# A change to a kernel

A Trainium2 kernel in Tile. Each change is traced through the code before it is run; then its result is given, and at the end why.

## The inputs

From the reference program:

~~~python
D_MODEL = 2048
BATCH = 1
SEQ = 256
DEPTH = 2
GRID_W = 64
CTX_LEN = 256
N_MIXERS = 3
EXPAND = 2
D_BRANCH = EXPAND * D_MODEL
FNET_GROUPS = 16
FNET_GROUP_DIM = D_BRANCH // FNET_GROUPS
ATTN_HEAD_DIM = 64
ATTN_Q_HEADS = D_BRANCH // ATTN_HEAD_DIM
ATTN_KV_HEADS = 8
ATTN_GROUP = ATTN_Q_HEADS // ATTN_KV_HEADS
WINDOW = 128
ATTN_BLOCK = 128
ROPE_BASE = 10000.0
GMLP_CHUNK = 128
GMLP_GROUPS = 16
GMLP_GROUP_DIM = D_BRANCH // GMLP_GROUPS
EPS = 1e-6
NEG_INF = -1e30
kernel_name = 'hybrid_fnet_swa_gmlp_prefix_dit'
_drawn_inputs = setup_inputs
def setup_inputs(seed: int = 0) -> dict:
    key = jax.random.key(seed)
    ks = jax.random.split(key, 18)
    n_of = [len(range(m, DEPTH, N_MIXERS)) for m in range(N_MIXERS)]
    kvw2 = 2 * ATTN_KV_HEADS * ATTN_HEAD_DIM
    def nrm(k, shape, s):
        return jax.random.normal(k, shape, jnp.float32) * s
    return {
        'x': nrm(ks[0], (BATCH, SEQ, D_MODEL), 1.0),
        'c': nrm(ks[1], (BATCH, D_MODEL), 1.0),
        'ctx': nrm(ks[2], (BATCH, CTX_LEN, D_MODEL), 1.0),
        'c_ctx': nrm(ks[3], (D_MODEL,), 1.0),
        'norm_g': 1.0 + nrm(ks[4], (DEPTH, D_MODEL), 0.02),
        'ada_w': nrm(ks[5], (DEPTH, D_MODEL, 3 * D_MODEL), 0.5 * D_MODEL ** -0.5),
        'ada_b': nrm(ks[6], (DEPTH, 3 * D_MODEL), 0.02),
        'w_out': nrm(ks[7], (DEPTH, D_BRANCH, D_MODEL), D_BRANCH ** -0.5),
        'fnet_w_in': nrm(ks[8], (n_of[0], D_MODEL, 2 * D_BRANCH), D_MODEL ** -0.5),
        'fnet_w_mix': nrm(ks[9], (n_of[0], FNET_GROUPS, FNET_GROUP_DIM, FNET_GROUP_DIM), FNET_GROUP_DIM ** -0.5),
        'attn_w_in': nrm(ks[10], (n_of[1], D_MODEL, 2 * D_BRANCH + kvw2), D_MODEL ** -0.5),
        'attn_sink': nrm(ks[11], (n_of[1], ATTN_Q_HEADS), 0.5),
        'gmlp_w_in': nrm(ks[12], (n_of[2], D_MODEL, 3 * D_BRANCH), D_MODEL ** -0.5),
        'gmlp_w_s': nrm(ks[13], (n_of[2], GMLP_GROUPS, GMLP_CHUNK, GMLP_CHUNK), GMLP_CHUNK ** -0.5),
        'gmlp_b_s': 1.0 + nrm(ks[14], (n_of[2], GMLP_GROUPS, GMLP_CHUNK), 0.02),
        'gmlp_ln_g': 1.0 + nrm(ks[15], (n_of[2], D_BRANCH), 0.02),
        'gmlp_ln_b': nrm(ks[16], (n_of[2], D_BRANCH), 0.02),
        'final_g': 1.0 + nrm(ks[17], (D_MODEL,), 0.02),
    }
def setup_inputs(seed=0):
    import zlib
    import numpy as np
    out = dict(_drawn_inputs(seed))
    spreads = {}
    factors = {'ctx': 4.084, 'norm_g': 8.0, 'ada_b': 4.499, 'attn_sink': 8.0, 'final_g': 2.823}
    for name, (base, spread) in spreads.items():
        noise = np.random.default_rng([zlib.crc32(name.encode()), seed]).standard_normal(out[name].shape)
        drawn = base * np.exp(spread * noise) if base else spread * noise
        out[name] = __import__('jax').numpy.asarray(drawn.astype(out[name].dtype))
    for name, factor in factors.items():
        out[name] = (out[name] * factor).astype(out[name].dtype)
    return out
~~~

## The kernel

This version passes the check below. Parts that the changes do not touch are left out, as marked.

~~~python
from contextlib import ExitStack, contextmanager, nullcontext
import numpy as np
import concourse.bass as bass
import concourse.tile as tile
from concourse import mybir
from concourse._compat import with_exitstack
from concourse.masks import make_identity
F32 = mybir.dt.float32
F32R = mybir.dt.float32r
F16 = mybir.dt.float16
AF = mybir.ActivationFunctionType
ALU = mybir.AluOpType
AX = mybir.AxisListType
P = 128
D = 2048
KT = D // P
DB = 4096
NB = DB // P
N = 256
G = 16
GD = 256
EPS = 1e-6
PS = 32768.0
# ... lines 24 to 26 left out
def tile_dit(ctx: ExitStack, tc: tile.TileContext, a: dict, out: bass.AP):
    nc = tc.nc
    V, S, PE, GP = nc.vector, nc.scalar, nc.tensor, nc.gpsimd
    const = ctx.enter_context(tc.tile_pool(name="const", bufs=1))
    rawp = ctx.enter_context(tc.tile_pool(name="raw", bufs=3))
    wsp = ctx.enter_context(tc.tile_pool(name="ws", bufs=6))
    actp = ctx.enter_context(tc.tile_pool(name="act", bufs=33))
    pp = ctx.enter_context(tc.tile_pool(name="ps", bufs=8, space=bass.MemoryType.PSUM))
    dram = ctx.enter_context(tc.tile_pool(name="dram", bufs=1, space=bass.MemoryType.DRAM))
    def psum():
        return pp.tile([P, 512], F32, tag="ps", name="ps")
    def raw(src, q=None):
        t = rawp.tile([P, D], F32, tag="raw", name="raw")
        n = src.shape[-1]
        last_dma[0] = (q or nc.sync).dma_start(t[:, :n], src).ins
        return t
    last_dma = [None]
    def act(dt=F32):
        return actp.tile([P, 512], dt, tag="act", name="act")
    def cload(name, shape, q=None, pool=const):
        t = pool.tile(shape, F32, tag=name, name=name)
        (q or nc.gpsimd).dma_start(t, a[name])
        return t
    last_cast, last_sub = [None], [None]
    def split(h, l, src, eng=V):
        last_cast[0] = S.copy(h, src).ins
        last_sub[0] = eng.tensor_tensor(l, src, h.bitcast(F32), op=ALU.subtract).ins
    def half_split(t, i):
        h = wsp.tile([P, 1024], F32R, tag="ws", name="wh")
        l = wsp.tile([P, 1024], F32R, tag="ws", name="wl")
        split(h, l, t[:, i * 1024 : (i + 1) * 1024])
        return h, l
    def tiny(dt=F32, n=1, tag="tn"):
        return adap.tile([P, n], dt, tag=tag, name="tn", bufs=12 if tag == "tn" else 3)
    def squares(t, c):
        for i in range(2):
            junk = actp.tile([P, 1024], BF16, tag="act", name="sq")
            S.activation(junk, t[:, i * 1024 : i * 1024 + 1024], AF.Square, accum_out=nrm[:, c % 4 * 2 + i : c % 4 * 2 + i + 1])
        return as_b(nrm[:, c % 4 * 2 : c % 4 * 2 + 2])
    def as_b(src):
        b = tiny(BF16, src.shape[-1], f"tb{src.shape[-1]}")
        S.copy(b, src)
        return b
    def all_sum(b):
        o = psum()
        n = b.shape[-1]
        for i in range(n):
            PE.matmul(o[:, 0:1], onesb, b[:, i : i + 1], start=i == 0, stop=i == n - 1)
        return o[:, 0:1]
    def bits(dst, src, *ops):
        ops = [(c, op) for op, c in ops] + [(None, None)]
        kw = dict(op0=ops[0][1])
        if ops[1][1] is not None:
            kw["op1"] = ops[1][1]
        V.tensor_scalar(dst, src, ops[0][0], ops[1][0], **kw)
    def up_by(e, base):
        s = tiny()
        V.tensor_scalar(s.bitcast(I32), e, -1.0, base, op0=ALU.mult, op1=ALU.add)
        V.tensor_scalar(s.bitcast(I32), s.bitcast(I32), 23, None, op0=ALU.logical_shift_left)
        return s
    def exponent(o, n):
        s, x = tiny(), tiny(I32)
        V.tensor_scalar(s, o, 2.0**-96, None, op0=ALU.max)
        V.tensor_scalar(x, s.bitcast(I32), n, None, op0=ALU.logical_shift_right)
        return x
    def weight_scale(b, ea):
        x, up, dn = tiny(I32), tiny(), tiny()
        V.tensor_scalar(x, all_sum(b).bitcast(I32), 24, 23, op0=ALU.logical_shift_right, op1=ALU.logical_shift_left)
        V.tensor_scalar(up.bitcast(I32), x, -1.0, 204.0 * 2**23, op0=ALU.mult, op1=ALU.add)
        V.tensor_scalar(dn.bitcast(I32), x, ea, 2.0**23, op0=ALU.add, op1=ALU.max)
        return up, dn
    def col_sum(cols):
        t = tiny()
        V.tensor_reduce(t, cols, axis=AX.X, op=ALU.add)
        return as_b(t)
    def sum_scale(b):
        s, x, up = tiny(), tiny(I32), tiny()
        V.tensor_scalar(s, all_sum(b), 2.0**-70, None, op0=ALU.max)
        V.tensor_scalar(x, s.bitcast(I32), 24, 23, op0=ALU.logical_shift_right, op1=ALU.logical_shift_left)
        V.tensor_scalar(up.bitcast(I32), x, -1.0, 204.0 * 2**23, op0=ALU.mult, op1=ALU.add)
        return x, up
    def split16(t, i, up):
        w = wsp.tile([P, 2, 1024], F16, tag="ws", name="wf")
        src = t[:, i * 1024 : (i + 1) * 1024]
        last_cast[0] = S.activation(w[:, 0], src, AF.Copy, scale=up).ins
        last_sub[0] = V.scalar_tensor_tensor(w[:, 1], src, up, w[:, 0], op0=ALU.mult, op1=ALU.subtract).ins
        return w[:, 0], w[:, 1]
    def ws_split(t):
        return [half_split(t, i) for i in range(2)]
    def mm3(o, wh, wl, xh, xl, start, stop):
        PE.matmul(o, wh, xh, start=start, stop=False)
        PE.matmul(o, wh, xl, start=False, stop=False)
        return PE.matmul(o, wl, xh, start=False, stop=stop).ins
    def rsqrt(pool, src, w, tag, ahead=None, high=None):
        v = pool.tile([P, w], F32, tag=tag + "v", name=tag + "v")
        t = pool.tile([P, w], F32, tag=tag + "s", name=tag + "s")
        r = pool.tile([P, w], F32, tag=tag + "r", name=tag + "r")
# ... lines 124 to 135 left out
    ident = const.tile([P, P], F32, name="ident")
    make_identity(nc, ident)
    ones = const.tile([P, 1], F32, name="ones")
    GP.memset(ones, 1.0)
    mhalf, pow_end = const.tile([P, 4], F32, name="mhalf"), [None]
    GP.memset(mhalf, -0.5)
    def bcast_rows(r4, dst):
        o = psum()
        for t in range(4):
            PE.matmul(o[:, t * P : (t + 1) * P], r4[:, t : t + 1].broadcast_to([P, P]), ident, start=True, stop=True)
        S.copy(dst, o)
    gs0 = const.tile([P, KT, 2], F32, name="gs0")
    sh0 = const.tile([P, KT, 2], F32, name="sh0")
    gt0 = const.tile([P, KT, 2], F32, name="gt0")
    gs1 = const.tile([P, KT, 2], F32, name="gs1")
    sh1 = const.tile([P, KT, 2], F32, name="sh1")
    gt1 = const.tile([P, KT, 1], F32, name="gt1")
# ... lines 153 to 156 left out
    fold_end = [None]
    def load_uh(g, kh, ld=raw, *until):
        return ld(a["wu"][g, kh], *until)[:, : 8 * 2 * 127].rearrange("p (k s c) -> p k s c", k=8, s=2)
    def fold_uh(v, g, kh):
        m = wsp.tile([P, 8, 127], F32, tag="ws", name="wm")
        fold_end[0] = V.tensor_tensor(m, v[:, :, 0, :], v[:, :, 1, :], op=ALU.subtract).ins
        if g < 2:
            t = wsp.tile([P, 8, 127], F32, tag="ws", name="wp")
# ... lines 165 to 172 left out
    def split_part(nm, t):
        l = wfp.tile([P, 8, 127], F32R, tag="wf", name=f"w{nm}l")
        h = wfp.tile([P, 8, 127], F32R, tag="wf", name=f"w{nm}h")
        split(h, l, t)
        return h, l
    def split_uh(v, m):
        return {"m": split_part("m", m), "p": split_part("p", v)}
    lay0 = ctx.enter_context(ExitStack())
    adap = lay0.enter_context(tc.tile_pool(name="ada", bufs=1))
    r_bc = adap.tile([P, 512], F32, name="r_bc")
    c32 = adap.tile([P, KT, 32], F32, name="c32")
    onesb = adap.tile([P, P], BF16, name="onesb")
    GP.memset(onesb, 1.0)
    nrm = adap.tile([P, 42], F32, name="nrm")
# ... lines 187 to 192 left out
    sx = sta.enter_context(tc.tile_pool(name="sx", reuse_waits="tile", bufs=1))
    with tc.tile_pool(name="st", reuse_waits="tile", bufs=1, side="right") as st:
        xn = [sx.tile([P, D], F32, name=f"xn{t}") for t in range(4)]
        for t in range(4):
            nc.sync.dma_start(xn[t], a["x2"][t * P : (t + 1) * P, :])
        ss = st.tile([P, 4], F32, name="ss")
        rr = st.tile([P, 4], F32, name="rr")
        f0 = st.tile([P, KT, 2], F32, name="f0")
        sh16 = st.tile([P, KT, 2], F32, name="sh16")
        dump = st.tile([P, D], F32, tag="raw2", name="dump", bufs=2)
        sxd = std.enter_context(tc.tile_pool(name="sxd", reuse_waits="tile", bufs=1, side="right"))
        dm = sxd.tile([P, 2, N], F32, name="dm")
        nc.scalar.dma_start(dm, a["dmat"])
        dh = sxd.tile([P, 4, N], F32R, name="dh")
        dl = sxd.tile([P, 4, N], F32R, name="dl")
        for t in range(4):
            S.activation(dump, xn[t], AF.Square, accum_out=ss[:, t : t + 1])
            r1 = rsqrt(st, ss[:, t : t + 1], 1, f"r{t}")
            V.tensor_copy(rr[:, t : t + 1], r1)
# ... lines 212 to 214 left out
        def raw_st(src, until, slots=7, kind=None):
            slot = min([r for r in ring[:slots] if kind in (None, r[0])], key=lambda r: r[1])
            slot[1] = until
            if slot[0] == "raw":
                return raw(src)
            t = (st if slot[0] == "raw2" else sxd).tile([P, D], F32, tag=slot[0], name=slot[0], bufs=2)
            nc.sync.dma_start(t[:, : src.shape[-1]], src)
            return t
        pe_end = [None]
        @contextmanager
        def pe_next():
            with tc.issue_after(pe_end[0]) if pe_end[0] else nullcontext():
                yield
# ... lines 228 to 230 left out
        def ada_tile(i):
            nb, which, kg = i // 8, 1 - i // 4 % 2, i % 4
            t = raw_st(a["awp"][which, nb, kg], i / 2)
            if kg == 0:
                oa[0] = psum()
            for j in range(4):
                with pe_next():
                    r = PE.matmul(oa[0][j * 32 : (j + 1) * 32, :], c32[:, kg * 4 + j, :], t[:, j * 512 : (j + 1) * 512], start=kg == 0, stop=kg == 3)
            pe_end[0] = r.ins
        def ada_rows():
            rows = st.tile([P, 512], F32, tag="rows", name="rows")
            rows_end[0] = S.copy(rows, oa[0]).ins
            return rows
        def ada_fin(nb, which, rows):
            o2 = psum()
            with pe_next():
                for j in range(4):
                    r = PE.transpose(o2[:, j * P : (j + 1) * P], rows[:, j * P : (j + 1) * P], ident)
            pe_end[0] = r.ins
            kq = slice(nb * 4, nb * 4 + 4)
            dst = (sh0, gs0)[which][:, kq, :]
            V.tensor_reduce(dst, o2.rearrange("p (a j s) -> p a s j", a=4, j=4)[:, :, 0:2, :], axis=AX.X, op=ALU.add)
            V.tensor_tensor(dst, dst, adab[:, 0, which, kq], op=ALU.add)
            if which:
                V.scalar_tensor_tensor(dst, dst, 1.0, ng[:, 0, kq], op0=ALU.add, op1=ALU.mult)
        def fix_f0(nb):
            kq = slice(nb * 4, nb * 4 + 4)
            V.tensor_scalar(sh16[:, kq], sh0[:, kq], 16.0, None, op0=ALU.mult)
            V.tensor_tensor(f0[:, kq], f0[:, kq], gs0[:, kq], op=ALU.mult)
            V.tensor_tensor(f0[:, kq], f0[:, kq], sh16[:, kq], op=ALU.add)
            for k in range(nb * 4, nb * 4 + 4):
                h, l = hx[k]
                V.tensor_copy(h[:, :, 0], f0[:, k, :])
                f0_end[0] = V.tensor_tensor(l[:, :, 0], f0[:, k, :], h[:, :, 0].bitcast(F32), op=ALU.subtract).ins
        xs, od = {}, {}
        def x_split(nb, ss_=(0, 1)):
            for s in ss_:
                hl = [wsp.tile([P, 1024], F32R, tag="ws", name=n_) for n_ in ("xh", "xl")]
                for t in range(2):
                    h, l = (w[:, t * 512 : (t + 1) * 512] for w in hl)
                    x = xn[s * 2 + t][:, nb * 512 : (nb + 1) * 512]
                    if nb:
                        split(h, l, x)
                    else:
                        V.tensor_copy(h, x)
                        V.tensor_tensor(l, x, h.bitcast(F32), op=ALU.subtract)
                    xs[nb, s * 2 + t] = (h, l)
        def dft_unit(k, ss_=(0, 1)):
            nb, j = k // 4, k % 4
            if k not in od:
                od[k] = psum()
            q = slice(j * P, (j + 1) * P)
            for s, tt in [(s, tt) for s in ss_ for tt in range(2)]:
                t = s * 2 + tt
                h, l = xs[nb, t]
                with pe_next():
                    r = mm3(od[k][:, s * N : (s + 1) * N], h[:, q], l[:, q], dh[:, t, :], dl[:, t, :], tt == 0, tt == 1)
            pe_end[0] = r
        def evac_dft(k):
            o = od.pop(k)
            r = act()
            S.copy(r, o)
            V.tensor_copy(f0[:, k, :], o[:, 0::N])
            hx.append(r)
        scale_end, scale_act = [None], [None]
        def scale_hx(k):
            r = hx[k]
            h, l = act(F32R), act(F32R)
            for s in range(2):
                q = slice(s * N, (s + 1) * N)
                scale_act[0] = S.activation(h[:, q], r[:, q], AF.Copy, scale=gs0[:, k, s : s + 1]).ins
                scale_end[0] = V.scalar_tensor_tensor(l[:, q], r[:, q], gs0[:, k, s : s + 1], h[:, q].bitcast(F32), op0=ALU.mult, op1=ALU.subtract).ins
            hx[k] = (h.rearrange("p (s j) -> p s j", s=2), l.rearrange("p (s j) -> p s j", s=2))
# ... lines 304 to 320 left out
        def sp_step(k):
            if k == 0:
                ou[0]["s"] = psum()[0:32, 0:260].rearrange("p (s j) -> p s j", s=2)
            h, l = hx[k]
            q = slice(k * 32, (k + 1) * 32)
            return mm3(ou[0]["s"], sph[:, q], spl[:, q], h[:, :, 0:130], l[:, :, 0:130], k == 0, k == KT - 1)
# ... lines 327 to 333 left out
        def fill_pe(n):
            for _ in range(n):
                g, nm, k = fill.pop(0)
                with pe_next():
                    r = sp_step(k) if nm == "s" else u_step(g, nm, k)
            pe_end[0] = r
        raws, pend = {}, []
        units = {2: (4, 5, 6), 3: (7, 8), 4: (9, 10, 11), 5: (12, 13), 6: (14, 15)}
        fills = {7: (8, 4)}
        def opening_step(p):
# ... lines 344 to 348 left out
            if p in (2, 4):
                x_split(p // 2 + 1, (0,))
            us_ = units.get(p, ())
            fl = fills.get(p, (4, 4))
            if p < 2:
                for k in range(4):
# ... lines 355 to 364 left out
            if p == 5:
                with pe_next():
                    bcast_rows(rr, r_bc)
            if pend:
                ada_fin(*pend.pop())
            ada_tile(2 * p)
            ada_tile(2 * p + 1)
            if p in uload:
                raws[uload[p]] = load_uh(*uload[p], raw_st, uhold[uload[p]], 5 if p == 7 else 7)
            if p % 2:
                pend.append((nb, which, ada_rows()))
            if us_:
                for k in us_:
# ... lines 378 to 391 left out
        wfp = us.enter_context(tc.tile_pool(name="wfp", reuse_waits="tile", bufs=8))
# ... lines 393 to 403 left out
        ua = us.enter_context(tc.tile_pool(name="ua", reuse_waits="tile", bufs=2))
        m_end = [None] * 3
        def load_m(g):
            m = ua.tile([P, 2, GD], F32, tag="m", name="m", bufs=1)
            nc.scalar.dma_start(m, a["wm"][g])
            mt = wsp.tile([P, 2, GD], F32, tag="ws", name="mt")
            lr = ua.tile([P, 2, GD], F32R, tag="ml", name="ml")
            mh = ua.tile([P, 2, GD], F32R, tag="mh", name="mh")
# ... lines 412 to 423 left out
            pqh = ua.tile([P, 512], F32R, tag="pqh", name="pqh")
            pql = ua.tile([P, 512], F32R, tag="pql", name="pql")
            split(pqh, pql, o)
            sp = ua.tile([96, GD], F32R, tag="sp", name="sp")
# ... lines 428 to 430 left out
        cst = ua.tile([P, 4, P], F32, name="cst", bufs=1)
        nc.scalar.dma_start(cst, a["cst"])
        ch = ua.tile([P, 4, P], F32R, name="ch", bufs=1)
        cl = ua.tile([P, 4, P], F32R, name="cl", bufs=1)
        mk = cload("mk", [96, G], nc.scalar, adap)
        wsr = wsp.tile([P, 512], F32, tag="ws", name="wsr")
        nc.scalar.dma_start(wsr, a["wsp"])
        ada_fin(*pend.pop())
        fix_f0(1)
        with tc.issue_after(rows_end[0]), tc.issue_after(f0_end[0]):
# ... lines 441 to 449 left out
        spw = wsp.tile([P, 1024], F32R, tag="ws", name="spw")
# ... lines 451 to 483 left out
        def split_ws(nm, t):
            l = wsp.tile([P, 8, 127], F32R, tag="ws", name=f"w{nm}l")
            h = wsp.tile([P, 8, 127], F32R, tag="ws", name=f"w{nm}h")
            split(h, l, t)
            return h, l
        def fold_2(kh, nm):
            v = v2[kh]
            if nm == "p":
                V.tensor_tensor(v[:, :, 0, :], v[:, :, 0, :], v[:, :, 1, :], op=ALU.add)
                return
            m = wsp.tile([P, 8, 127], F32, tag="ws", name="wm")
            fold_end[0] = V.tensor_tensor(m, v[:, :, 0, :], v[:, :, 1, :], op=ALU.subtract).ins
            return m
# ... lines 497 to 530 left out
        rows = ada_rows()
        for kh in range(2):
            wu[2][kh]["p"] = split_part("p", v2[kh][:, :, 0, :])
        fill_pe(4)
        ada_fin(3, 0, rows)
        fix_f0(3)
        fill_pe(len(fill))
    fd = [dram.tile([P, 512], F32, name=f"fd{b}") for b in range(NB)]
    up = us.enter_context(tc.tile_pool(name="up", reuse_waits="tile", bufs=2))
# ... lines 540 to 542 left out
    def after_evac(g):
        with tc.issue_after(evacs[g][0]), tc.issue_after(evacs[g][1]):
            yield
    asp = up.tile([96, 2, 130], F32R, name="asp", bufs=1)
    ea = adap.tile([P, 1], F32, name="ea")
    def h_bound():
        m = adap.tile([P, 2], F32, name="hm")
        V.tensor_reduce(m[:, 0:1], gs0.rearrange("p k s -> p (k s)"), axis=AX.X, op=ALU.max, apply_absolute_value=True)
        V.tensor_reduce(m[:, 1:2], sh0.rearrange("p k s -> p (k s)"), axis=AX.X, op=ALU.max, apply_absolute_value=True)
        V.scalar_tensor_tensor(m[:, 0:1], m[:, 0:1], 46.0, m[:, 1:2], op0=ALU.mult, op1=ALU.add)
        return as_b(m[:, 0:1])
    def h_scale(b):
        x = exponent(all_sum(b), 23)
        V.tensor_scalar(ea, x, -91.0, 2.0**23, op0=ALU.add, op1=ALU.mult)
        up = up_by(x, 268.0)
        for t in (gs0, sh0):
            V.tensor_scalar(t, t, up, None, op0=ALU.mult)
    for g in range(G):
        for j in {13: (8, 9), 14: (10, 11)}.get(g, (g - 5,) if 5 <= g < 13 else ()):
            t = up.tile([P, 1024], F32, name="pz", tag="pz", bufs=1)
            src = a["wz0"][j // 2] if j < 8 else a["wz"][j // 2 - 4]
            with tc.issue_after(evacs[g - 2][0]):
                nc.sync.dma_start(t, src[:, j % 2 * 1024 : j % 2 * 1024 + 1024])
                S.activation(t, t, AF.Square, accum_out=nrm[:, 30 + j : 31 + j])
        if g == 13:
            with tc.issue_after(evacs[g - 2][1]), tc.issue_after(evacs[g - 2][0]):
# ... lines 569 to 575 left out
        if g == 3:
            with tc.issue_after(f0_end[0]):
                f3 = [fold_uh(load_uh(g, kh), g, kh) for kh in range(2)]
            w = [split_uh(*f3[0]), {"m": split_part("m", f3[1][1])}]
            with tc.issue_after(ft_end[0]), tc.issue_after(ft_end[2]):
                w[1]["p"] = split_part("p", f3[1][0])
            mix1 = ft_end[0]
        elif g == 4:
            w = []
            for kh in range(2):
                with tc.issue_after((mix0, mix1)[kh]):
                    v, m = fold_uh(load_uh(g, kh), g, kh)
                    w.append({"m": split_part("m", m)})
                    if kh == 0:
                        w[0]["p"] = split_part("p", v)
        elif g > 4:
            with tc.issue_after(evacs[g - 2][1]):
                f3 = [fold_uh(load_uh(g, kh), g, kh) for kh in range(2)]
            w = [{"m": split_part("m", f3[0][1])}]
            v = f3[1][0]
        else:
            w = wu[g]
        if g == 0:
            am = []
            for i in range(2):
                mh = up.tile([P, 2, P], F32R, name=f"mh{i}", bufs=1)
                ml = up.tile([P, 2, P], F32R, name=f"ml{i}", bufs=1)
# ... lines 603 to 617 left out
        def part(xs, ks=range(KT)):
            for nm, c0, c1 in xs:
                if nm not in oa:
                    oa[nm] = psum()[0:127, 0 : 2 * (c1 - c0)].rearrange("p (s j) -> p s j", s=2)
            for k in ks:
                for nm, c0, c1 in xs:
                    wh, wl = w[k // 8][nm]
                    h, l = hx[k]
                    r = mm3(oa[nm], wh[:, k % 8, :], wl[:, k % 8, :], h[:, :, c0:c1], l[:, :, c0:c1], k == 0, k == KT - 1)
            return r
# ... lines 628 to 648 left out
        ph = up.tile([127, 2, 130], F32R, tag="aph", name="aph")
        pl = up.tile([127, 2, 130], F32R, tag="apl", name="apl")
        split(ph, pl, oa["p"])
        evacs.append((last_cast[0], last_sub[0]))
        def mix(g=g, mh=mh, ml=ml, ph=ph, pl=pl, pqh=pqh, pql=pql, sp=sp):
            for db in range(2):
# ... lines 655 to 663 left out
                gsb = up.tile([P, 2, P], F32, tag="gsb", name="gsb")
                S.copy(gsb, gv)
                ft = up.tile([P, 2, N], F32, tag="ft", name="ft")
# ... lines 667 to 670 left out
                ft_end[2] = S.copy(ft[:, :, 128:129], gcv[:, :, 128:129]).ins
                (nc.gpsimd if 0 < g < G - 2 else nc.scalar).dma_start(fd[g * 2 + db], ft.rearrange("p s j -> p (s j)"))
        if g == G - 1:
            mix()
    us.close()
    def ada_done(i):
        layer, which, dst = ((0, 2, gt0), (1, 1, gs1), (1, 0, sh1), (1, 2, gt1))[i]
        ns = dst.shape[-1]
        V.tensor_tensor(dst, acc[:, i, 0, :, 0:ns], acc[:, i, 1, :, 0:ns], op=ALU.add)
        V.tensor_tensor(dst, dst, adab[:, layer, which, :, 0:ns], op=ALU.add)
        if (layer, which) == (1, 1):
            V.scalar_tensor_tensor(dst, dst, 1.0, ng[:, 1], op0=ALU.add, op1=ALU.mult)
    def ada_jobs():
        for pieces in ((0,), (1, 2, 3)):
            for kh in range(2):
                cb = adap.tile([P, 2, 1024], F32, tag="cb", name="cb")
                with tc.issue_after(hs_end[2]):
                    nc.gpsimd.dma_start(cb, a["crow"][:, kh].broadcast_to([P, 2, 1024]))
                with tc.issue_after(hs_end[1]):
                    S.activation(cb, cb, AF.Silu)
                order = [(i, fg) for i in pieces for fg in range(8)]
                if kh == 1 and len(pieces) == 3:
                    thirds = [(3, fg) for fg in range(8)]
                    order = order[:4] + [o for pair in zip(order[4:12], thirds) for o in pair] + order[12:16]
                if True:
                    for i, fg in order:
                        for f in range(2):
                            q = slice(f * 1024, f * 1024 + 1024)
                            if f == 0 and not out0[0]:
                                wf = adat.tile([P, 1024], F32, tag="zr", name="zr", bufs=2)
                                nc.sync.dma_start(wf, a["adw"][i, kh, fg][:, q])
                            elif not out0[0]:
                                wf = wsp.tile([P, 1024], F32, tag="ws", name="wa")
                                nc.sync.dma_start(wf, a["adw"][i, kh, fg][:, q])
                            else:
                                if f == 0:
                                    w = raw(a["adw"][i, kh, fg])
                                wf = w[:, q]
                            for s in range(2 if i < 3 else 1):
                                V.tensor_tensor_reduce(junk if s == 0 and i < 3 else wf, wf, cb[:, s], 1.0, 0.0, ALU.mult, ALU.add, acc[:, i, kh, fg * 2 + f, s : s + 1])
                        if kh == 1 and fg == 7:
                            ada_done(i)
                        yield
# ... lines 714 to 716 left out
    ada = ada_jobs()
    adat = lay0.enter_context(tc.tile_pool(name="adat", bufs=1))
    junk = adat.tile([P, 1024], F32, name="junk")
    acc = adat.tile([P, 4, 2, KT, 2], F32, name="acc")
    scn = adat.tile([P, 100], F32, name="scn")
    ysc = nrm[:, 8:16]
    scans, pend = iter(range(64)), []
    def scan_sums():
        while pend:
            t, j = pend.pop(0)
            S.activation(t, t, AF.Square, accum_out=scn[:, j : j + 1])
    def scan_loads(n):
        for j in [next(scans) for _ in range(n)]:
            for q in range(2):
                t = act()
                c = (j % 2 * 2 + q) * 512
                nc.gpsimd.dma_start(t, a["wo0"][j // 32, j % 32 // 2][:, c : c + 512])
                pend.append((t, j * 2 + q - 64 * (j >= 36)))
    def keep(dst, src):
        V.tensor_copy(dst, src)
        return dst
    def half_sum(sw):
        return [col_sum(scn[:, sw * 8 : sw * 8 + 64])] + [col_sum(scn[:, 72:100])] * (sw == 0)
    def half_scale(sw, sums_):
        x, up = sum_scale(sums_[0])
        if sw == 0:
            xy, uy = sum_scale(sums_[1])
            keep(ysc[:, 0:1].bitcast(I32), xy)
            keep(ysc[:, 1:2], uy)
        up_ = keep(ysc[:, 2 + 3 * sw : 3 + 3 * sw], up)
        both, dn = ysc[:, 3 + 3 * sw : 4 + 3 * sw], ysc[:, 4 + 3 * sw : 5 + 3 * sw]
        V.tensor_tensor(both, up_, ysc[:, 1:2], op=ALU.mult)
        V.tensor_scalar(dn.bitcast(I32), x, ysc[:, 0:1].bitcast(I32), -27.0 * 2**23, op0=ALU.add, op1=ALU.add)
        return up_, both, dn
    with tc.tile_pool(name="yp", reuse_waits="tile", bufs=32) as ypool:
        ys = []
        for b in range(NB):
            y = ypool.tile([P, 512], F32, tag="y", name="y")
            ys.append(y)
        hs = []
        hs_end = [None] * 3
        def make_hs(k):
            xt = act()
            hs_end[2] = nc.gpsimd.dma_start(xt, a["xT"][:, k, :]).ins
            hl = actp.tile([P, 1024], F16, tag="act", name="act")
            h, l = hl[:, 0:512], hl[:, 512:1024]
# ... lines 763 to 769 left out
            hs.append((h, l))
        yy, osc, ysq = {}, [], {}
        def y_split0(i):
            for j in range(2):
                k = i % 16 * 2 + j
                if k < 28:
                    if i < 16:
                        t = (ypool if k else actp).tile([P, 1024], F16, tag="y" if k else "act", name="y")
# ... lines 778 to 781 left out
                else:
                    h, l, up = act(F32R), act(F32R), osc[i // 16][1]
                last_cast[0] = S.activation(h, ys[k], AF.Copy, scale=up).ins
                last_sub[0] = V.scalar_tensor_tensor(l, ys[k], up, h if k < 28 else h.bitcast(F32), op0=ALU.mult, op1=ALU.subtract).ins
                yy[i, j] = (h, l)
        if True:
            def z_out(b, o, dn):
                y = ys[b]
                z = act()
                S.activation(z, o, AF.Silu, scale=dn)
                V.tensor_tensor(y, y, z, op=ALU.mult)
                if b < 28:
                    ysq[b] = z
                for i in [i for i in ysq if i < b]:
                    S.activation(ysq.pop(i), ys[i], AF.Square, accum_out=scn[:, 72 + i : 73 + i])
                if b >= 4:
                    with tc.issue_after(hs_end[0]) if b < 8 else nullcontext():
                        for _ in range(0 if b in (12, 20) else 1):
                            next(ada)
            zt, sc, sb = {}, {}, {4 + i: as_b(nrm[:, 38 + 2 * i : 40 + 2 * i]) for i in range(2)}
            def z_load(b):
                if b < NB:
                    zt[b] = raw(a["wz"][b - 4])
                    if b > 5:
                        sb[b] = squares(zt[b], b)
# ... lines 807 to 824 left out
            for b in range(4):
                with tc.issue_after(last_dma[0]):
                    nc.sync.dma_start(ys[b], fd[b])
            for b in range(4):
                z_out(b, o4[b], dn4)
            z_load(5)
            for b in range(4, NB):
                t, (up_, dn_) = zt.pop(b), sc.pop(b)
                w = [split16(t, i, up_) for i in range(2)]
                z_load(b + 2)
                with tc.issue_after(last_dma[0]):
                    nc.sync.dma_start(ys[b], fd[b])
                o = psum()
                for k in range(KT):
# ... lines 839 to 852 left out
                    q = slice((k % 8) * P, (k % 8 + 1) * P)
                    r = mm3(o, wh[:, q], wl[:, q], hs[k][0], hs[k][1], k == 0, k == KT - 1)
                z_out(b, o, dn_)
                scan_sums()
                scan_loads(1 + b % 2 if b < 28 else 0)
            out0[0] = True
        x1, sqs = [], []
        def evac0(k, o):
            t = xin.pop(0)
            t2 = act()
            for s in range(2):
                q = slice(s * N, (s + 1) * N)
                V.scalar_tensor_tensor(t[:, q], o[:, q], gt0[:, k, s : s + 1], t[:, q], op0=ALU.mult, op1=ALU.add)
                if k >= 14:
                    sq_end[0] = S.activation(t2[:, q], t[:, q], AF.Square).ins
            x1.append(t)
            if k < 14:
                S.activation(t2, t, AF.Square)
            if 0 < k < 13:
                V.tensor_tensor(sqs[0], sqs[0], t2, op=ALU.add)
            else:
                sqs.append(t2)
        def row_sums(i):
            for t in range(4):
                st_end[0] = PE.matmul(sums[i // 2][:, (i % 2 * 4 + t) * 64 : (i % 2 * 4 + t + 1) * 64], sqs[i][:, t * P : (t + 1) * P], ones.broadcast_to([P, 64]), start=True, stop=True).ins
# ... lines 878 to 881 left out
        for i in range(32):
            sw, kg = i // 16, i % 16
            if kg == 0:
                o = [psum() for _ in range(8)]
            wr = raw(a["wo0"][sw, kg])
            w = [split16(wr, j, osc[sw][0]) for j in range(2)] if kg < 14 else ws_split(wr)
            if sw == 0:
                scan_sums()
                scan_loads({0: 3, 3: 3, 6: 1, 7: 1, 8: 1, 9: 1, 10: 3, 12: 3}.get(i, 2) if i < 14 else 0)
            if i == 14:
                osc.append(half_scale(1, half_sum(1)))
            if kg == 14:
                q = gt0[:, sw * 8 : sw * 8 + 8].rearrange("p k s -> p (k s)")
                V.tensor_scalar(q, q, osc[sw][2], None, op0=ALU.mult)
            if i in range(1, 31):
                y_split0(i + 1)
# ... lines 898 to 900 left out
            if kg >= 12:
                for k in range(sw * 8 + (kg - 12) * 2, sw * 8 + (kg - 12) * 2 + 2):
                    t = act()
                    nc.gpsimd.dma_start(t, a["xT"][:, k, :])
                    xin.append(t)
            with tc.issue_after(last_sub[0]) if i < 2 or 11 < i < 19 else nullcontext():
                for _ in range(ada_rate.get(i, 1)):
                    next(ada)
            edge = kg in (0, 15)
            for j, b in [(j, b) for b in range(8) for j in range(2)] if edge else [(j, b) for j in range(2) for b in range(8)]:
# ... lines 911 to 919 left out
                if kg == 15 and j == 1:
                    evac0(sw * 8 + b, o[b])
    x1d = dram.tile([2, P, D], F32, name="x1d")
    gated = dram.tile([1, D], F32, name="gated")
    def x1_turn(tb, c):
        o = psum()
        for j in range(4):
            PE.transpose(o[:, j * P : (j + 1) * P], x1[c * 4 + j][:, tb * P : (tb + 1) * P], ident)
        t = act()
        S.copy(t, o)
        nc.sync.dma_start(x1d[tb, :, c * 512 : (c + 1) * 512], t)
    sums.append(psum())
    for i in (2, 3):
        row_sums(i)
    ssum = [const.tile([P, 4], F32, name=f"ssum{i}") for i in range(2)]
    for d, b in zip(ssum, sums):
        V.tensor_reduce(d, b.rearrange("p (i t c) -> p t i c", i=2, t=4)[:, :, :, 0], axis=AX.X, op=ALU.add)
    r4h = const.tile([P, 4], F32R, name="r4h")
    r4l = const.tile([P, 4], F32R, name="r4l")
# ... lines 939 to 941 left out
    with tc.issue_after(st_end[0]):
        o = psum()
        PE.transpose(o[0:KT, 0:P], gt1.rearrange("p k s -> p (k s)"), ident)
        gr = const.tile([KT, P], F32, name="gr")
        S.copy(gr, o[0:KT, 0:P])
        with tc.issue_after(pow_end[0]):
            nc.gpsimd.dma_start(gated.rearrange("o (k p) -> (o k) p", p=P), gr)
        for c, tb in ((0, 0), (0, 1), (1, 0), (1, 1), (2, 0)):
            x1_turn(tb, c)
# ... lines 951 to 957 left out
    l1c = ctx.enter_context(tc.tile_pool(name="l1c", reuse_waits="tile", bufs=1))
# ... lines 959 to 961 left out
    nsink = l1c.tile([P, 64], F32, name="nsink")
    V.tensor_scalar(nsink, sink, -1.0, None, op0=ALU.mult)
    V.tensor_scalar(sink, sink, -float(np.log(PS)), None, op0=ALU.add)
    def roped(dst, src, tb, pool, tag="rt", eng=V):
        t2 = pool.tile([P, 512], F32, tag=tag, name="rt")
        sv = src.rearrange("p (h d) -> p h d", d=64)
        eng.tensor_tensor(dst.rearrange("p (h d) -> p h d", d=64), sv, rope[:, 0, tb, :].unsqueeze(1).broadcast_to([P, 8, 64]), op=ALU.mult)
        s4 = src.rearrange("p (h a t i) -> p h a t i", a=2, t=2, i=16)
        t4 = t2.rearrange("p (h a t i) -> p h a t i", a=2, t=2, i=16)
        sn = rope[:, 1, tb, :].rearrange("p (a t i) -> p a t i", a=2, t=2)
        for t in range(2):
            eng.tensor_tensor(t4[:, :, :, t, :], s4[:, :, :, 1 - t, :], sn[:, :, t, :].unsqueeze(1).broadcast_to([P, 8, 2, 16]), op=ALU.mult)
        eng.tensor_tensor(dst, dst, t2, op=ALU.add)
    with tc.tile_pool(name="h1", reuse_waits="tile", bufs=16) as h1p:
        hx1 = []
        v01, vs = [], []
        dsc = h1p.tile([P, 8], F32, name="dsc", bufs=1)
        kT = []
        with tc.tile_pool(name="kvp", reuse_waits="tile", bufs=2) as kvp:
            hc1 = []
            oner = kvp.tile([P, P], F32R, name="oner", bufs=1)
            S.activation(oner, ident, AF.Identity, bias=1.0, scale=0.0)
            for k in range(KT):
                hx = h1p.tile([P, 512], F32R, tag="h1", name="h1")
                hc = kvp.tile([P, 512], F32R, tag="h1c", name="h1c", bufs=16)
                t = kvp.tile([P, 512], F32, tag="ht", name="ht")
# ... lines 988 to 1035 left out
            dn = [actp.tile([P, 4, 2, 64], F32, tag="act", name="dn") for _ in range(2)]
            for i in range(2):
                V.tensor_scalar(dn[i].bitcast(I32), ex[:, i * N : (i + 1) * N].rearrange("p (h d) -> p h d", d=64).unsqueeze(2).broadcast_to([P, 4, 2, 64]), 23, None, op0=ALU.logical_shift_left)
            for tb in range(4):
                t = vs[tb][0]
                va = actp.tile([P, 8, P], F16, tag="act", name="v")
# ... lines 1042 to 1049 left out
        with tc.tile_pool(name="at", reuse_waits="tile", bufs=2) as at:
            kk, qq, obs, szs = {}, {}, {}, {}
            defer = []
            def w1_next():
                n = kg1[0]
                kg1[0] += 1
                if n % 2 == 0:
                    raw1[0] = raw(a["wo1a"][n // 2])
                return half_split(raw1[0], n % 2)
            def y_split(k):
                if 16 <= k < 24:
                    t = act(F32R)
                else:
                    t = (h1p if k < 16 else fin[0]).tile([P, 512], F32R, tag="h1" if k < 16 else "ys", name="ys", bufs=16)
                split(t[:, 0:N], t[:, N : 2 * N], y1[k // 2][:, (k % 2) * N : (k % 2 + 1) * N], GP if k < 24 else V)
                yh.append(t)
            def o1_step(k, os_, wh, wl):
                while len(yh) <= min(k + 4, NB - 1) and (len(yh) < 24 or fin):
                    y_split(len(yh))
                for tb in range(2):
                    mm3(os_[tb], yh[k][:, tb * P : (tb + 1) * P], yh[k][:, N + tb * P : N + (tb + 1) * P], wh, wl, k == 0, k == NB - 1)
            slot = [0]
            ident16 = []
            def k_turn(hp):
                o = psum()
                for tb in range(4):
                    PE.transpose(o[:, tb * P : (tb + 1) * P], kr[tb][:, hp * P : (hp + 1) * P], ident)
                t = act()
                S.copy(t, o)
                kT.append(t)
            def d_turn(half):
                o = psum()
                for j in range(4):
                    PE.transpose(o[:, j * P : (j + 1) * P], dn[half][:, j].rearrange("p c d -> p (c d)"), ident)
                V.tensor_copy(dsc[:, half * 4 : half * 4 + 4], o[:, 0::P])
            def prep_kk(hk):
                kkh = at.tile([P, 512], F32R, tag="kkh", name="kkh")
                kkl = at.tile([P, 512], F32R, tag="kkl", name="kkl")
                b = (hk % 2) * 64
                src = kT[hk // 2][b : b + 64, :]
                for c in (0, 64):
                    S.copy(kkh[c : c + 64, :], src)
                for c in (0, 64):
                    GP.tensor_tensor(kkl[c : c + 64, :], src, kkh[b : b + 64, :].bitcast(F32), op=ALU.subtract)
                kk[hk] = (kkh, kkl)
# ... lines 1095 to 1109 left out
            def q_turn(hk, p2, qr):
# ... lines 1111 to 1115 left out
                qa = at.tile([P, 512], F32R, tag="qa", name="qa", bufs=3)
                qb = at.tile([P, 512], F32R, tag="qb", name="qb", bufs=3)
# ... lines 1118 to 1143 left out
            def prep(u):
                kind, n, i, _ = u
                if kind == "o":
                    return w1_next()
                src = (kind, n, i // 2)
                if src not in raws1:
                    raws1[src] = raw(a["wq"][n, i // 2] if kind == "q" else a["wz1"][n])
                return half_split(raws1[src], i % 2)
            ready = {}
            def emit_unit():
# ... lines 1154 to 1158 left out
                if pos[0] + 1 < len(ulist):
                    ready[pos[0] + 1] = prep(ulist[pos[0] + 1])
                w = ready.pop(pos[0])
                pos[0] += 1
                kind, n, i, o = u
# ... lines 1164 to 1170 left out
                if kind == "q":
                    if i == 0:
                        o += [psum(), psum()]
                    if (n, i) == (0, 4):
                        with tc.issue_after(last_cast[0]):
                            prep_kk(0)
                    for j in range(2):
# ... lines 1178 to 1183 left out
                else:
# ... lines 1185 to 1193 left out
                    if i == 1:
                        th = at.tile([P, N], F32, tag="th", name="th", bufs=3)
                        zs = at.tile([P, N], F32, tag="zs", name="zs", bufs=1)
# ... lines 1197 to 1203 left out
            def emit_y(blk):
                if blk not in szs or (blk, 1) not in obs or blk in ydone:
                    return
                ydone.add(blk)
                if blk % 2 == 0:
                    y1.append(act())
                V.scalar_tensor_tensor(y1[blk // 2][:, (blk % 2) * N : (blk % 2 + 1) * N], obs[blk, 1], dsc[:, blk // 4 : blk // 4 + 1], szs.pop(blk), op0=ALU.mult, op1=ALU.mult)
            def stage_s(i):
                hk, blk, hh = i // 8, i // 2, i % 2
# ... lines 1213 to 1215 left out
                pt = [at.tile([P, 512], F32, tag="p", name="p", bufs=3) for _ in range(2)]
                mx = at.tile([P, 2], F32, tag="mx", name="mx")
                sm = at.tile([P, 2], F32, tag="sm", name="sm")
                es = at.tile([P, 2], F32, tag="es", name="es")
# ... lines 1220 to 1227 left out
                for tb in range(2):
                    S.activation(pt[tb], so[tb], AF.Exp, bias=mx[:, tb : tb + 1], scale=-1.0, accum_out=sm[:, tb : tb + 1])
                S.activation(es, mx, AF.Exp, bias=sink[:, i : i + 1])
                V.scalar_tensor_tensor(sm, sm, 1.0 / PS, es, op0=ALU.mult, op1=ALU.add)
                V.reciprocal(sm, sm)
                ft = at.tile([P, 8, 2, P], F16, tag="ft", name="ft", bufs=3)
                fs = []
                for tb in range(2):
                    if i < 62:
                        f = at.tile([P, 1024], F16, tag="f", name="f", bufs=3)
                    else:
                        f = actp.tile([P, 1024], F16, tag="act", name="f")
# ... lines 1240 to 1242 left out
                    if i < 62:
                        nc.sync.dma_start_transpose(ft[:, :, tb, :], f)
                return ft, fs
            def stage_t(ft, fs):
                for tb in range(2):
                    o = pp.tile([P, 8, P], F16, tag="ps", name="ps")
                    for j in range(8):
                        PE.transpose(o[:, j, :], fs[tb][:, j * P : (j + 1) * P], ident16[0])
                    (S.copy if tb == 0 else V.tensor_copy)(ft[:, :, tb, :], o)
            def stage_o(i, ft, fs):
# ... lines 1253 to 1258 left out
                if hh == 0:
                    obs[blk, 0] = at.tile([P, N], F32, tag="ob", name="ob", bufs=4)
                ob = obs[blk, 0]
                t = at.tile([64, N], F32, tag="ot", name="ot", bufs=1)
# ... lines 1263 to 1268 left out
            for i in range(first):
# ... lines 1270 to 1276 left out
                if i >= 8 and defer:
                    defer.pop(0)[1]()
            def filler():
                j = slot[0]
                slot[0] += 1
                emit_unit()
                if defer and defer[0][0] + 2 < j:
                    defer.pop(0)[1]()
            pts = {}
            for i in range(66):
                if i % 8 == 0:
                    while defer:
                        defer.pop(0)[1]()
                if i == 62:
                    t = actp.tile([P, 1024], F16, tag="act", name="ident16")
# ... lines 1292 to 1298 left out
                if i >= 2:
                    stage_o(i - 2, *pts.pop(i - 2))
                filler()
        with tc.tile_pool(name="fin", reuse_waits="tile", bufs=1) as fp:
            fin.append(fp)
            gbc = fp.tile([P, D], F32, name="gbc")
            nc.gpsimd.dma_start(gbc, gated.broadcast_to([P, D]))
            x2 = []
            for tb in range(2):
                x2.append([act() for _ in range(4)])
                for c in range(4):
                    nc.gpsimd.dma_start(x2[tb][c], x1d[tb, :, c * 512 : (c + 1) * 512])
            fg = fp.tile([P, D], F32, name="fg")
            nc.gpsimd.dma_start(fg, a["fg"].broadcast_to([P, D]))
            ss = fp.tile([P, 9], F32, name="ss")
            sum_end = [None]
            def evac(tb, cb, o, c0=0, c1=512, col=None, square=True):
                col = tb * 4 + cb if col is None else col
                q, qx = slice(cb * 512 + c0, cb * 512 + c1), slice(c0, c1)
                t, x = act()[:, 0 : c1 - c0], x2[tb][cb][:, qx]
                V.tensor_tensor(t, o[:, qx], gbc[:, q], op=ALU.mult)
                sum_end[0] = V.tensor_tensor(x, x, t, op=ALU.add).ins
                if square:
                    S.activation(t, x, AF.Square, accum_out=ss[:, col : col + 1])
                if cb < 3:
                    GP.tensor_tensor(x, x, fg[:, q], op=ALU.mult)
            for k in range(24, NB, 2):
                w = w1_next()
# ... lines 1327 to 1344 left out
            def step(k, tb, wh, wl, q=slice(0, 512), first=0, last=NB - 1):
                mm3(o[tb][:, q], yh[k][:, tb * P : (tb + 1) * P], yh[k][:, N + tb * P : N + (tb + 1) * P], wh[:, q], wl[:, q], k == first, k == last)
            def finish(tb):
                s2, v, t2, r = (fp.tile([P, 1], F32, tag=n_, name=n_, bufs=2) for n_ in ("s2", "fv", "ft", "fr"))
# ... lines 1349 to 1358 left out
                wide = rawp.tile([P, D], F32, tag="raw", name="wide")
                for c, c0, c1 in ((2, 0, 256), (0, 0, 512), (2, 256, 512), (3, 0, 512), (1, 0, 512)):
                    t = x2[tb][c][:, c0:c1]
                    q = slice(c * 512 + c0, c * 512 + c1)
                    if c == 3:
                        V.scalar_tensor_tensor(wide[:, q], t, r, fg[:, q], op0=ALU.mult, op1=ALU.mult)
                        q = slice(1280, D)
                        t = wide[:, q]
# ... lines 1367 to 1371 left out
                    else:
                        S.activation(t, t, AF.Copy, scale=r)
                    (nc.scalar if tb and c == 1 else nc.sync).dma_start(out[tb * P : (tb + 1) * P, q], t)
            held = []
            for kg in range(8):
# ... lines 1377 to 1408 left out
def _perm():
    j = np.arange(N)
    return np.where(j <= 128, j, 384 - j)
# ... lines 1412 to 1458 left out
    wf = i["fnet_w_in"][0]
# ... lines 1460 to 1485 left out
_OUT = (N, D)
def kernel(**inputs):
    import concourse.bacc as bacc
    from concourse.bass_utils import run_bass_kernel_spmd
    inputs = {k: np.asarray(v) for k, v in inputs.items()}
    arrays = _layout(inputs)
    nc = bacc.Bacc("TRN2", target_bir_lowering=False, num_devices=1)
    aps = {k: nc.dram_tensor(f"in_{k}", v.shape, F32, kind="ExternalInput").ap() for k, v in arrays.items()}
    out = nc.dram_tensor("out_0", _OUT, F32, kind="ExternalOutput").ap()
    with tile.TileContext(nc, schedule_with_timeline_sim=True) as tc:
        tile_dit(tc, aps, out)
    r = run_bass_kernel_spmd(nc, [{f"in_{k}": v for k, v in arrays.items()}], core_ids=[0])
    return r.results[0]["out_0"][np.argsort(_perm())][None]
~~~

## The check

Each version is built for the chip and then run in the instruction-level simulator with its race detector on. The run must end, and the outputs must be finite and agree with the reference within bounds. A version can fail by a data race, a semaphore race, a deadlock, NaN or inf, wrong values, a read of memory that it has not written, or a refusal by the build. The simulator fills memory that was never written with NaN and refuses most reads of bytes that still belong to an earlier tile. Tile gives a tile its slot at its first write; tiles of one tag take their slots in the order in which the code first writes them, while other ready work may be reordered; a deadlock over slots is found when the kernel is built.

## Change 1, to the kernel above

~~~diff
--- before.py
+++ after.py
@@ -718,7 +718,7 @@
     adat = lay0.enter_context(tc.tile_pool(name="adat", bufs=1))
     junk = adat.tile([P, 1024], F32, name="junk")
     acc = adat.tile([P, 4, 2, KT, 2], F32, name="acc")
-    scn = adat.tile([P, 100], F32, name="scn")
+    scn = adat.tile([P, 108], F32, name="scn")
     ysc = nrm[:, 8:16]
     scans, pend = iter(range(64)), []
     def scan_sums():
@@ -731,12 +731,12 @@
                 t = act()
                 c = (j % 2 * 2 + q) * 512
                 nc.gpsimd.dma_start(t, a["wo0"][j // 32, j % 32 // 2][:, c : c + 512])
-                pend.append((t, j * 2 + q - 64 * (j >= 36)))
+                pend.append((t, j * 2 + q - 64 * (j >= 40)))
     def keep(dst, src):
         V.tensor_copy(dst, src)
         return dst
     def half_sum(sw):
-        return [col_sum(scn[:, sw * 8 : sw * 8 + 64])] + [col_sum(scn[:, 72:100])] * (sw == 0)
+        return [col_sum(scn[:, sw * 16 : sw * 16 + 64])] + [col_sum(scn[:, 80:108])] * (sw == 0)
     def half_scale(sw, sums_):
         x, up = sum_scale(sums_[0])
         if sw == 0:
@@ -792,8 +792,6 @@
                 V.tensor_tensor(y, y, z, op=ALU.mult)
                 if b < 28:
                     ysq[b] = z
-                for i in [i for i in ysq if i < b]:
-                    S.activation(ysq.pop(i), ys[i], AF.Square, accum_out=scn[:, 72 + i : 73 + i])
                 if b >= 4:
                     with tc.issue_after(hs_end[0]) if b < 8 else nullcontext():
                         for _ in range(0 if b in (12, 20) else 1):
@@ -853,8 +851,7 @@
                     q = slice((k % 8) * P, (k % 8 + 1) * P)
                     r = mm3(o, wh[:, q], wl[:, q], hs[k][0], hs[k][1], k == 0, k == KT - 1)
                 z_out(b, o, dn_)
-                scan_sums()
-                scan_loads(1 + b % 2 if b < 28 else 0)
+                scan_loads((2 if b % 3 else 1) if b < 28 else 0)
             out0[0] = True
         x1, sqs = [], []
         def evac0(k, o):
@@ -886,8 +883,9 @@
             wr = raw(a["wo0"][sw, kg])
             w = [split16(wr, j, osc[sw][0]) for j in range(2)] if kg < 14 else ws_split(wr)
             if sw == 0:
-                scan_sums()
-                scan_loads({0: 3, 3: 3, 6: 1, 7: 1, 8: 1, 9: 1, 10: 3, 12: 3}.get(i, 2) if i < 14 else 0)
+                with tc.issue_after(last_cast[0]):
+                    scan_sums()
+                scan_loads({6: 1, 7: 1, 8: 1, 9: 1}.get(i, 2) if i < 14 else 0)
             if i == 14:
                 osc.append(half_scale(1, half_sum(1)))
             if kg == 14:
~~~

### Trace

1. The diff, hunk by hunk.
 - `scn` in `adat` grows from 100 to 108 fp32 columns (32 bytes per partition).
 - `scan_loads` changes its wrap from `j >= 36` to `j >= 40`. `half_sum` now reads `scn[:, sw * 16 : sw * 16 + 64]` and, for `sw == 0`, `scn[:, 80:108]`.
 - `z_out` loses the loop that squares `ys[i]` into `scn[:, 72 + i : 73 + i]`, with `ysq.pop(i)` (tag "act") as output.
 - The `b` loop loses `scan_sums()`, and its load counts become `2 if b % 3 else 1`.
 - The `i` loop wraps `scan_sums()` in `tc.issue_after(last_cast[0])` and changes its load counts.

2. Is the diff complete between hunks? The headers are -792/+792, -853/+851 and -886/+883. Two lines leave in hunk 3 and one in hunk 4, and the offsets agree. The left-out lines between 839 and 852, and 878 to 881, are therefore unchanged.

3. Do the load counts still add up? Old: b = 4..27 gave 12 * 1 + 12 * 2 = 36, matching the old wrap. New: the multiples of 3 in 4..27 are 6, 9, ..., 27, eight trips of 1, and the other sixteen trips give 2, so 8 + 32 = 40. In the `i` loop, i = 6..9 gives 4 and the other ten of 0..13 give 20, so 24. The sum is 64, so `next(scans)` never runs dry. This closes on arithmetic.

4. Do the columns match? j = 0..31 maps to columns 0..63, which is half 0. j = 32..39 maps to 64..79. j = 40..63 maps to 80 - 64 = 16 up to 127 - 64 = 63. `half_sum(1)` reads 16..79, which is exactly 64 columns of the second half. The intended layout is consistent.

5. Who writes `scn[:, 80:108]`? `scan_sums` reaches at most column 79. The only printed writer of the y columns was the removed activation, at 72 + i for i = 0..27, columns 72..99. Columns 100..107 did not exist before, so no unchanged line was written for them. `half_sum(0)` still reduces all 28 columns, and the result becomes `xy` and `uy`, used in `both` and `dn`. That is a read of bytes nobody writes, if the kernel reaches the simulator.

6. What waits went with the removed `scan_sums()`? In the `b` loop it consumed `pend`: each pair is an "act" tile filled by `nc.gpsimd.dma_start(t, a["wo0"]...)`, and `S.activation(t, t, AF.Square, ...)` is its last accessor. After the change the printed `b` loop has only `scan_loads`. Lines 839 to 852 are left out. The printed passing code drained `pend` only at the end of each trip, and nothing printed shows a second drain there.

7. Slots of tag "act": `actp` has `bufs=33`. `make_hs` takes a `[P, 1024]` F16 tile `hl` per k, 16 in all, and `hs[k][0], hs[k][1]` are read by `mm3` for every b up to 31. That leaves at most 17. The first trips of the `b` loop:
 - b = 4: 4 % 3 = 1, two scans, 4 tiles.
 - b = 5: 4 more, 8 pending.
 - b = 6: one scan, 2 tiles, 10 pending.
 - b = 7: 4 more, 14 pending.
 - b = 8: 4 more, 18 pending, above the 17 slots.
 - b = 27, the last load trip: 80 tiles pending in total.
 Before the change each trip squared the pairs of the previous trip, so at most 4 scan tiles were pending.

8. Could the scheduler run the squares early and free the slots? The squares are now traced at i = 0 inside `tc.issue_after(last_cast[0])`. Just before them, `w = [split16(wr, j, osc[sw][0]) ...]` set `last_cast[0]` to the second cast of i = 0. The squares are on ScalarE, the cast's engine, so the edge applies and they cannot move ahead of that cast.

9. Could that cast run early? Its output is a tile of tag "ws" with 6 slots, and its input is a tile of tag "raw" with 3 slots. Tiles of one tag are first written in code order, so the ws tiles of b = 9..31 come first. Each trip's two split pairs are released only after its matmuls. Those matmuls write `o = psum()`, whose 8 banks are freed by `S.activation(z, o, AF.Silu, scale=dn)` in `z_out`. That activation writes `z = act()`, which stands behind the scan tiles in tag order.

10. The cycle: the tag-"act" write at about b = 8 or 9 waits for a scan tile's release. The scan tile waits for its square. The square waits for the i = 0 cast. The cast waits for the ws slots of b = 31, those for their matmuls, those for PSUM, and PSUM for the `z` of a later trip, which waits for the "act" slot. No DMA timing breaks it. Removing the y squares releases each `z` after `V.tensor_tensor(y, y, z, ...)`, but that recovers only one slot per trip against 80 tiles.

11. Would a left-out drain of `pend` in lines 839 to 852 open the cycle? It would, and the finding of step 5 would then be first, since a drain writes at most column 79. With no drain, `half_sum(0)`, which must be traced before i = 0 uses `osc[0]`, also reads columns 0..63 before any write to `scn`. Whether the builder objects to that while tracing is unknown behaviour.

12. Remaining places. The growth of 32 bytes is small. The new slices are fp32 SBUF operands of a VectorE reduction along the free dimension, which is legal. Overwriting columns 16..63 after `half_sum(0)` reads them is an ordinary write-after-read on one tile, which Tile tracks.

13. Weighing: two faults follow from removed lines. The slot cycle on tag "act" is met when the kernel is built, before anything executes, and on the printed lines it holds on every schedule. The never-written columns 80..107 would be refused by the simulator if the build came through. The forecast is a deadlock over slots, with the unwritten read as the next most likely outcome.

Verdict before the run: it deadlocks (chance of passing: 2 in 100).

### Result

The version deadlocked.

~~~text
DeadlockException: Deadlock detected!
Tile cb_5473 (needed by I-5474, InstDMACopy from kernel.py::688) is waiting for a slot of tag 'cb' (without tag= or offset=, a tile's tag is its name) of pool 'ada' (bufs=1); all of that tag's slots are held by cb_4662.
Tile act_5043 (needed by I-5044, InstDMACopy from kernel.py::733) is waiting for a slot of tag 'act' (without tag= or offset=, a tile's tag is its name) of pool 'act' (bufs=33); all of that tag's slots are held by act_4193, act_4205, act_4214, act_4226, act_4285, act_4297, act_4306, act_4318, act_4377, act_4389, act_4398, act_4410, act_4469, act_4481, act_4490, act_4502, act_4673, act_4675, act_4677, act_4679, act_4765, act_4767, act_4769, act_4771, act_4857, act_4859, act_4945, act_4947, act_4949, act_4951, act_5037, act_5039, act_5041.
Tile raw_5323 (needed by I-5324, InstDMACopy from kernel.py::41) is waiting for a slot of tag 'raw' (without tag= or offset=, a tile's tag is its name) of pool 'raw' (bufs=3); all of that tag's slots are held by raw_5051, raw_5139, raw_5231.
Tile zr_5660 (needed by I-5661, InstDMACopy from kernel.py::701) is waiting for a slot of tag 'zr' (without tag= or offset=, a tile's tag is its name) of pool 'adat' (bufs=2); all of that tag's slots are held by zr_5476, zr_5568.
If the tiles on a line above must be live at the same time, raise bufs= for their tag or give some of them another tag.
  line 1493, in kernel: with tile.TileContext(nc, schedule_with_timeline_sim=True) as tc:
~~~

## Trying a fix

Steps 7 to 10 found it: 16 of the 33 held `act` slots fit `hs`, the other 17 scan tiles, and act_5043 is the fourth of `b = 8`. The trip needs its `scan_sums()` back; the `y` squares of step 5 return at column 80.

~~~diff
--- before.py
+++ after.py
@@ -793,4 +793,6 @@
                 if b < 28:
                     ysq[b] = z
+                for i in [i for i in ysq if i < b]:
+                    S.activation(ysq.pop(i), ys[i], AF.Square, accum_out=scn[:, 80 + i : 81 + i])
                 if b >= 4:
                     with tc.issue_after(hs_end[0]) if b < 8 else nullcontext():
@@ -852,4 +854,5 @@
                     r = mm3(o, wh[:, q], wl[:, q], hs[k][0], hs[k][1], k == 0, k == KT - 1)
                 z_out(b, o, dn_)
+                scan_sums()
                 scan_loads((2 if b % 3 else 1) if b < 28 else 0)
             out0[0] = True
~~~

At most four scan tiles now wait between trips, and the last are squared at `b = 28`, so columns 0 to 79 are written before the `i` loop; the `y` squares fill 80 to 107, all that `half_sum(0)` reads. The kept `issue_after` ties a square only to its own trip's cast, with four tiles pending. Left are the 32 added bytes per partition and left-out lines that may name old columns. Passing is likely. Chance of passing: 88 in 100.

The patched version passed the check.

The run confirms that both restored pieces together pass; neither was run alone, and the patched version was not run on a chip. It cures the fault. It gives up the removal of both squarings from the `b` loop, while the 40 and 24 loads, the new columns and the `i` loop's `issue_after` stay. The squares could instead follow `split16` in each `b` trip, as in the `i` loop.

## Why change 1 failed

The rule: by the statement of the check, a tile takes a slot at its first write, in code order within its tag. Its release depends on all its accessors, so it keeps the slot until the last of them has run. Before the change, `scan_sums()` in each `b` trip stood between one trip's scan loads and the next.

The second rule, also from the check, is that a version can fail by a read of memory that it has not written; the removed loop in `z_out` had written the `y` columns.

On a chip. The build stops while the instructions are being ordered, so no program exists and nothing reaches a chip.

The trace in hindsight. The forecast was right, and by the real cause. Steps 7 to 10 decided it. Step 10's "at about b = 8 or 9" is now fixed: the block is in b = 8.

That `make_hs` holds 16 slots through these trips, and that the unprinted lines of step 11 hold no drain, rested on partly hidden code. The message fits both.

The second fault, columns 80..107 of `scn` read with no printed writer, was never met by a run of its own: the build stopped first, and the patched version writes those columns.

To carry over. When a change moves the last reader of rotating tiles out of a loop that still allocates them, add up the tiles pending per trip against the tag's `bufs` less the long-lived holders, and check whether the new place of the reader lies behind later tiles of the same tag, directly or through waits on other tags, as here through `ws` and PSUM.
